# A change to a kernel

A Trainium2 kernel in raw Bass. Each change is traced through the code before it is run; then its result is given, and at the end why.

## The inputs

From the reference program:

~~~python
D_MODEL = 1024
BATCH = 1
SEQ = 512
DEPTH = 2
N_EVEN = (DEPTH + 1) // 2
N_ODD = DEPTH // 2
NORM_EPS = 1e-6
D_FF = 4 * D_MODEL
LRU_WIDTH = D_MODEL // 2
LRU_BLOCKS = 8
LRU_BLOCK = LRU_WIDTH // LRU_BLOCKS
CONV_WIDTH = 4
LRU_C = 8.0
RWKV_WIDTH = D_MODEL // 2
RWKV_HEAD = 64
RWKV_HEADS = RWKV_WIDTH // RWKV_HEAD
DECAY_LORA = 64
AAA_LORA = 64
GATE_LORA = 128
RWKV_LN_EPS = 64e-5
RWKV_COLS = 3 * RWKV_WIDTH + DECAY_LORA + AAA_LORA + GATE_LORA
AB_IN = 2 * LRU_WIDTH + RWKV_COLS
RET_HEADS = 4
RET_QK = D_MODEL
RET_V = 2 * D_MODEL
RET_DK = RET_QK // RET_HEADS
RET_DV = RET_V // RET_HEADS
RET_CHUNK = 128
RET_EPS = 1e-6
ROPE_BASE = 10000.0
RET_IN = 2 * RET_QK + 2 * RET_V
kernel_name = "hybrid_rglru_rwkv7_retention_trunk"
~~~

The reference program's inputs, by name, type and shape:

~~~text
x: float32 [1, 512, 1024]
norm_mix_pre: float32 [2, 1024]
norm_mix_post: float32 [2, 1024]
norm_ffn_pre: float32 [2, 1024]
norm_ffn_post: float32 [2, 1024]
ffn_w_in: float32 [2, 1024, 4096]
ffn_w_out: float32 [2, 4096, 1024]
ab_w_in: float32 [1, 1024, 2816]
ab_w_out: float32 [1, 1024, 1024]
lru_conv_w: float32 [1, 4, 512]
lru_conv_b: float32 [1, 512]
lru_wa: float32 [1, 8, 64, 64]
lru_ba: float32 [1, 512]
lru_wx: float32 [1, 8, 64, 64]
lru_bx: float32 [1, 512]
lru_lambda: float32 [1, 512]
rwkv_mu: float32 [1, 1792]
rwkv_w0: float32 [1, 512]
rwkv_w2: float32 [1, 64, 512]
rwkv_a0: float32 [1, 512]
rwkv_a2: float32 [1, 64, 512]
rwkv_g2: float32 [1, 128, 512]
rwkv_k_k: float32 [1, 512]
rwkv_k_a: float32 [1, 512]
rwkv_r_k: float32 [1, 512]
rwkv_ln_w: float32 [1, 512]
rwkv_ln_b: float32 [1, 512]
ret_w_in: float32 [1, 1024, 6144]
ret_w_out: float32 [1, 2048, 1024]
~~~

## The kernel

This version passes the check below. Parts that the changes do not touch are left out, as marked.

~~~python
from contextlib import ExitStack
import numpy as np
import concourse.bass as bass
from concourse import mybir
F32 = mybir.dt.float32
F32R = mybir.dt.float32r
ALU = mybir.AluOpType
ACT = mybir.ActivationFunctionType
P = 128
D = 1024
T = 512
KT = D // P
TT = T // P
FF = 4 * D
EPS = 1e-6
C = 64
NCH = T // C
PAIRS = 4
LRU_C = 8.0
LN_EPS = 64e-5
EXP_HALF = float(np.exp(-0.5))
RET_HEADS = 4
RET_DV = 512
CHUNK = 2048
RING = 3
QUARTERS = 4
def in_chunk(pair):
    return 4 * pair if pair else 1
def out_chunk(pair):
    return 7 + 4 * pair if pair + 1 < PAIRS else 16
AG_CHUNKS = [in_chunk(pair) + 2 for pair in range(PAIRS)]
FFN0_CHUNK = 17
RET_CHUNK0 = FFN0_CHUNK + 8 * QUARTERS
RET_AT = [RET_CHUNK0 + c for c in (0, 6, 14, 22)]
RET_LAST = RET_HEADS - 1
FFN1_CHUNK = RET_CHUNK0 + 8 * RET_HEADS
ALL_CHUNKS = FFN1_CHUNK + 8 * QUARTERS
V_NORM = 0
V_MU_LORA = 2 * 4 * KT
V_LAM = V_MU_LORA + 2
V_MIX = V_LAM + PAIRS
V_ONE = V_MIX + 3 * PAIRS
NVEC = V_ONE + 1
P_W2A2, P_G2, P_WA, P_WX, P_VEC = 0, 128, 256, 320, 384
(Q_W0, Q_A0, Q_KK, Q_KA, Q_RK, Q_CW, _, _, _, Q_CB, Q_BA, Q_BX, Q_LNW,
 Q_LNB) = range(P_VEC, P_VEC + 14)
NPAIR = P_VEC + 14
K_EYE, K_EYE2, K_HEAD1, K_HEADS = 0, 128, 192, 194
K_D16T, K_D16, K_O, K_LT, K_LE = (322 + 64 * i for i in range(5))
K_RESET = 322 + 64 * 5
NCONST = K_RESET + T
R_COS, R_SIN, R_DECAY = 0, T, 2 * T
NRET = 2 * T + RET_HEADS * T
SERIES = {
    "low_rank_products": "lin_w lin_a lin_g",
    "key_norms": "kk_sum kk_spread rk_sum",
# ... lines 57 to 63 stand in the diff
    "head_squares": "ys yc_sq ln_root",
    "copied_by_act": "m2_s z_by_token m4_s m4_ts e4_s v_by_token dt_s x2_s po_s yz_s yx_s k_by_token t1z_s b_by_token w1_s",
    "lru_factors": "lru_r lru_i lru_tanh lru_a lru_root gelu",
    "summed_by_dve": "nn nt o nt_n m2_ts arb m4_i e2_s azk m8_i ark po_ts ipt ip2 t1x_s w2_s g_s q_s",
    "unit_added_by_pool": "nt_i e1",
    "key_vectors": "cumlog cumlog_before k_factor kk_floor k_new kd_ready kk_inv rd_ready rk_ready pc_ready kk_ready "
                   "z_ready b_plain b_ready bonus",
    "lru_steps": "lru_iu lru_scale lru_drive lru_h ya_ready",
    "head_outputs": "yc ln_inv yn y_affine y_bonus yb_ready",
}
SERIES_OF = {name: (group, k, len(names.split())) for group, names in SERIES.items()
             for k, name in enumerate(names.split())}
def constants():
    c = np.zeros((P, NCONST), np.float32)
    row, col = np.arange(P)[:, None] % C, np.arange(C)[None, :]
    c[:, K_EYE:K_EYE + P] = np.eye(P)
    c[:, K_EYE2:K_EYE2 + C] = row == col
    head = np.arange(P) // C
    c[:, K_HEAD1:K_HEAD1 + 2] = head[:, None] == np.arange(2)[None, :]
    c[:, K_HEADS:K_HEADS + P] = head[:, None] == head[None, :]
    for at, r, k in ((K_D16T, col, row), (K_D16, row, col)):
        c[:, at:at + C] = (r > k) & (r // 16 == k // 16)
    c[:, K_O:K_O + C] = (row > col) & (row // 16 != col // 16)
    c[:, K_LT:K_LT + C] = row < col
    c[:, K_LE:K_LE + C] = row <= col
    c[:, K_RESET:] = np.arange(T)[None, :] % C != 0
    r = np.zeros((P, NRET), np.float32)
    inv = (1.0 / (np.float32(10000.0) ** (np.arange(P, dtype=np.float32) / P))).astype(np.float32)
    ang = (inv[:, None] * np.arange(T, dtype=np.float32)[None, :]).astype(np.float32).astype(np.float64)
    r[:, R_COS:R_COS + T] = np.cos(ang)
    r[:, R_SIN:R_SIN + T] = np.sin(ang)
    rel = np.arange(T)[None, :] - np.arange(P)[:, None]
    for h in range(RET_HEADS):
        decay = np.exp(np.log1p(-2.0 ** (-5.0 - h)) * np.maximum(rel, 0)) / 16.0
        r[:, R_DECAY + h * T:R_DECAY + (h + 1) * T] = np.where(rel >= 0, decay, 0.0)
    return c, r
class Count:
    def __init__(self):
        self.n = [0] * 8
    def next(self, b):
        self.n[b] += 1
        return self.n[b]
    def now(self, b):
        return self.n[b]
def trunk_kernel(nc, x, weights, pairs, vectors, const, ret_const, last_gain, out):
    with ExitStack() as ctx:
        def sb(name, cols, dt=F32):
            return ctx.enter_context(nc.sbuf_tensor(name, [P] + (cols if isinstance(cols, list) else [cols]), dt))
        sems = {}
        def S(name):
            name = SERIES_OF.get(name, (name,))[0]
            if name not in sems:
                sems[name] = ctx.enter_context(nc.semaphore(name))
            return sems[name]
        def nth(name, n):
            if name not in SERIES_OF:
                return S(name), n
            _, place, size = SERIES_OF[name]
            return S(name), (n - 1) * size + place + 1
        h = sb("h", [KT, T])
        f_at = (nc.sbuf_base + 31) // 32 * 32
        f = sb("f", [KT, T])
        fT = nc.alloc_sbuf_tensor_at("fT", [P, TT, D], F32, offset=f_at)
        XH = sb("XH", [KT, T], F32R)
        XL = sb("XL", [KT, T], F32R)
        ring = (nc.sbuf_base + 31) // 32 * 32
        sb("ring", RING * 2 * CHUNK + 8)
        raw, WL, WH = [], [], []
        for i in range(RING):
            at = ring + i * 8 * CHUNK
            raw.append(nc.alloc_sbuf_tensor_at(f"raw{i}", [P, CHUNK], F32, offset=at))
            WL.append(nc.alloc_sbuf_tensor_at(f"WL{i}", [P, CHUNK], F32R, offset=at))
            WH.append(nc.alloc_sbuf_tensor_at(f"WH{i}", [P, CHUNK], F32R, offset=at + 4 * CHUNK))
        cst = sb("cst", NCONST)
        vec = sb("vec", NVEC)
        rB = sb("rB", T)
        small = sb("small", [4, TT])
        pre_root, pre_rstd, post_root, post_rstd = (small[:, i, :] for i in range(4))
        epsc = sb("epsc", 3)
        sp = sb("sp", [12, PAIRS])
        squares = sb("squares", [3, TT])
        ARENA = 88512
        start = nc.sbuf_base + (ring - nc.sbuf_base) % 2048
        sb("arena", (start - nc.sbuf_base + ARENA) // 4 + 8)
        class Place:
            def __init__(self, at=start):
                self.at = at
            def __call__(self, name, cols, dt=F32):
                cols = cols if isinstance(cols, list) else [cols]
                t = nc.alloc_sbuf_tensor_at(name, [P] + cols, dt, offset=self.at)
                self.at += (int(np.prod(cols)) * 4 + 31) // 32 * 32
                assert self.at <= start + ARENA, (name, self.at - start)
                return t
        norm = Place()
        sq, sums, hn = norm("sq", [KT, T]), norm("sums", [2, T]), norm("hn", [2, T])
# ... lines 159 to 173 stand in the diff
        kkm, kkroot, kkinv, lnroot, lninv, PC = (ab(n, 8) for n in
                                                 ("kkm", "kkroot", "kkinv", "lnroot", "lninv", "PC"))
        ffn = Place(NORM)
        AH, AL = ffn("AH", [KT, T], F32R), ffn("AL", [KT, T], F32R)
        relu, squared = ffn("relu", [2, T]), ffn("squared", [2, T])
        hT, gain_row = ffn("hT", [TT, D]), ffn("gain_row", D)
        uT = nc.alloc_sbuf_tensor_at("uT", [P, TT, D], F32, offset=start)
        gates = Place()
        sg, rt = gates("sg", [4, T]), gates("rt", [4, T])
        re = Place(NORM)
        qkH, qkL, qk, BH, BL, yv = ([] for _ in range(6))
        for i in range(2):
            at = re.at
            over = Place(at)
            qH, kH = over(f"qH{i}", [2, T], F32R), over(f"kH{i}", [2, T], F32R)
            qL, kL = over(f"qL{i}", [2, T], F32R), over(f"kL{i}", [2, T], F32R)
            over = Place(at + 16 * T)
            q, k = over(f"q{i}", [2, T]), over(f"k{i}", [2, T])
            qkH.append((qH, kH))
            qkL.append((qL, kL))
            qk.append((q, k))
            BH.append(re(f"BH{i}", [4, T], F32R))
            yv.append(nc.alloc_sbuf_tensor_at(f"yv{i}", [P, 4, T], F32, offset=re.at))
            BL.append(re(f"BL{i}", [4, T], F32R))
        VH = re("VH", [TT, T], F32R)
        VL = nc.alloc_sbuf_tensor_at("VL", [P, TT, T], F32R, offset=start + 16 * T)
        SC_AT, NSC = [0, 512, 896, 1152], 1280
        SH = re("SH", NSC, F32R)
        Sc = nc.alloc_sbuf_tensor_at("Sc", [P, NSC], F32, offset=re.at)
        SL = re("SL", NSC, F32R)
        rc = re("rc", NRET)
        ysq = hn
        twin = [ctx.enter_context(nc.psum_tensor(f"bank{2 * i}", [P, 2 * T], F32)) for i in range(4)]
        bank = [twin[i // 2][:, i % 2 * T:(i % 2 + 1) * T] for i in range(8)]
        eye = cst[:, K_EYE:K_EYE + P]
        eye2 = cst[:, K_EYE2:K_EYE2 + C]
        heads = cst[:, K_HEADS:K_HEADS + P]
        head1 = cst[:, K_HEAD1:K_HEAD1 + 2]
        ones1 = vec[:, NVEC - 1:NVEC]
        X = [(XH[:, kt, :], XL[:, kt, :]) for kt in range(KT)]
        A = [(AH[:, kt, :], AL[:, kt, :]) for kt in range(KT)]
        B = [[(BH[i][:, k, :], BL[i][:, k, :]) for k in range(4)] for i in range(2)]
        def chunked(t):
            return t[:].rearrange("p (c t) -> p c t", t=C)
        def table(k):
            return cst[:, k:k + C][:, None, :].to_broadcast([P, NCH, C])
        def gain(layer, kind, kt):
            i = V_NORM + (layer * 4 + kind) * KT + kt
            return vec[:, i:i + 1]
        def pv(q, pair):
            return pp[pair % 2][:, q:q + 1]
        def size(c):
            return CHUNK // 2 if c in AG_CHUNKS else CHUNK
        def first_half_hi(act, c):
            act.wait_ge(S(f"half_loaded{c}"), 16)
            nc.scalar.activation(WH[c][:, :CHUNK // 2], raw[c][:, :CHUNK // 2], ACT.Copy).then_inc(S("half_hi"), 1)
        def second_half_hi(act, c):
            act.wait_ge(S(f"raw_loaded{c}"), 16)
            nc.scalar.activation(WH[c][:, CHUNK // 2:], raw[c][:, CHUNK // 2:], ACT.Copy).then_inc(S("w_hi"), 1)
        def first_half_lo(dve, c):
            dve.wait_ge(S("half_hi"), c + 1)
# ... lines 235 to 257 left out
        def units(pe, use, banks, ws, xs, left=0, tile_ready=None, part=None):
# ... lines 259 to 348 left out
        def pre_sums_dve(dve, m):
            for i in range(3):
# ... lines 351 to 353 left out
                nc.vector.tensor_tensor(sum_a, sum_a if i else sq[:, 0, :], sq[:, 2 * i + 2, :],
                                        ALU.add).then_inc(S("hsq_sum_a"), 1)
        def pre_sums_pool(pool, m):
            for i in range(3):
# ... lines 358 to 360 left out
                nc.gpsimd.tensor_tensor(sum_b, sum_b if i else sq[:, 1, :], sq[:, 2 * i + 3, :],
                                        ALU.add).then_inc(S("hsq_sum_b"), 1)
# ... lines 363 to 365 left out
        def post_sum_pool(pool, m):
            for i in range(3):
# ... lines 368 to 370 left out
                nc.gpsimd.tensor_tensor(sum_a, sum_a if i else sq[:, 0, :], sq[:, 2 * i + 2, :],
                                        ALU.add).then_inc(S("fsq_sum_a"), 1)
        def post_sum_dve(dve, m, i):
# ... lines 374 to 376 left out
            nc.vector.tensor_tensor(sum_b, sum_b if i else sq[:, 1, :], sq[:, 2 * i + 3, :],
                                    ALU.add).then_inc(S("fsq_sum_b"), 1)
        def add_to_h(ops, kt):
            ops.tensor_tensor(h[:, kt, :], h[:, kt, :], hn[:, kt % 2, :],
                              ALU.add).then_inc(S("h_odd" if kt % 2 else "h_even"), 1)
# ... lines 382 to 400 left out
        def add_to_f(dve, use, b, m, first):
# ... lines 402 to 405 left out
            else:
                nc.vector.tensor_tensor(f[:, m, :], f[:, m, :], bank[b][:], ALU.add).then_inc(S(f"acc_free{b}"), 1)
# ... lines 408 to 458 left out
        def out_by_token_dve(dve, use, c, q):
            def part(x, t, n):
                return x[:, t, n * T:(n + 1) * T]
            def stored(t):
                dve.wait_ge(S("token_rstd"), t + 1)
                for n in range(2):
                    dve.wait_ge(S("token_term"), n * TT + t + 1)
                    nc.vector.scalar_tensor_tensor(part(hT, t, n), part(uT, t, n), post_rstd[:, t:t + 1], part(hT, t, n),
                                                   ALU.mult, ALU.add).then_inc(S("out_ready"), 1)
            for n, banks in enumerate(TOKEN_BANKS):
                split_lo(dve, c + 6 + 2 * n)
                for t, b in enumerate(banks):
# ... lines 471 to 474 left out
                    else:
                        nc.vector.tensor_tensor(part(fT, t, n), part(fT, t, n), bank[b][:],
                                                ALU.add).then_inc(S(f"acc_free{b}"), 1)
                    if q == QUARTERS - 1:
# ... lines 479 to 482 left out
                        if n:
                            dve.wait_ge(S("token_squares"), TT + t + 1)
                            nc.vector.tensor_tensor(squares[:, 2, t:t + 1], squares[:, 0, t:t + 1], squares[:, 1, t:t + 1],
                                                    ALU.add).then_inc(S("token_sum"), 1)
# ... lines 487 to 590 left out
        def in_unit(pe, use, name, pair, part=(0, KT)):
# ... lines 592 to 598 left out
        def in_evac(dve, use, name, pair):
# ... lines 600 to 605 left out
            dst = {"r": Ur[:, 1:], "k": Uk[:, 1:], "v": Uv[:, 1:], "ax": Uax[:, 3:], "ag": Uag[:]}[name]
# ... lines 607 to 627 left out
        def two_turned(pe, pr, lhsT, rhs, signal):
            for i, par, j in CH:
                rows, cols = ROWS[j], square(par, i)
                mm = pe.matmul(two_sums(pr, j, par, i), lhsT[rows, cols], rhs[rows, :, cols], start=True, stop=True)
            mm.then_inc(S(signal), 1)
# ... lines 633 to 641 left out
        def turned(pe, pr, lhsT, rhs, signal):
            for i, par, j in CH:
                rows, cols = ROWS[j], square(par, i)
                mm = pe.matmul(bank[2 * pr + j][ROWS[par], i * C:(i + 1) * C], lhsT[rows, cols], rhs[rows, cols],
                               start=True, stop=True)
            mm.then_inc(S(signal), 1)
# ... lines 648 to 652 left out
        def of_twin(pr, w=0):
            return twin[pr][:].rearrange("p (b x) -> p b x", b=2)[:, :, w * T // 2:(w + 1) * T // 2]
        def halves(t):
            return t[:].rearrange("p (b x) -> p b x", b=2)
        def blocks_of_twin(pr, w=0):
            return twin[pr][:].rearrange("p (b x t) -> p b x t", b=2, t=C)[:, :, w * NCH // 2:(w + 1) * NCH // 2, :]
        def blocks(t):
            return t[:].rearrange("p (b i t) -> p b i t", b=2, t=C)
        def by_parity(t):
            return t[:].rearrange("p (i b t) -> p b i t", b=2, t=C)
# ... lines 663 to 683 left out
        def out_units(pe, use, pair, ms=range(KT)):
# ... lines 685 to 696 left out
        def front_pe(pe, use, p):
            def need(*names):
                for name in names:
                    pe.wait_ge(*nth(name, p + 1))
# ... lines 701 to 703 left out
            def low_ranks():
                w = pp[p % 2]
                pe.wait_ge(S(f"pp_loaded{p % 2}"), 16 * (p // 2) + 16)
                pe.matmul(bank[3][:], w[0:C, P_W2A2:P_W2A2 + P], lora[0:C, :], start=True, stop=True).then_inc(S("lin_w"), 1)
                pe.matmul(bank[4][:], w[C:P, P_W2A2:P_W2A2 + P], lora[C:P, :], start=True, stop=True).then_inc(S("lin_a"), 1)
            if p == PAIRS:
# ... lines 710 to 714 left out
                head_sums(pe, 6, ARK, "y_var")
# ... lines 716 to 729 left out
            else:
# ... lines 731 to 735 left out
                head_sums(pe, 6, ARK, "y_var")
# ... lines 737 to 753 left out
            pe.matmul(bank[2][:], pp[p % 2][:, P_G2:P_G2 + P], gate_in[:], start=True, stop=True).then_inc(S("lin_g"), 1)
            in_unit(pe, use, "v", p)
            need("lru_in", "decay_rate", "iclr")
            pe.wait_ge(S("gate_blocks"), 4 * p + 4)
            pe.matmul(bank[3][:], BDa[:], lax[:], start=True, stop=True).then_inc(S("gate_r"), 1)
            pe.matmul(bank[4][:], BDx[:], lax[:], start=True, stop=True).then_inc(S("gate_i"), 1)
            in_unit(pe, use, "ag", p)
            if p in FILLED:
                out_units(pe, use, p - 1, range(4))
        def chunks_pe(pe, use, p):
            def need(*names):
                for name in names:
                    pe.wait_ge(*nth(name, p + 1))
            def between(n):
                if p in FILLED:
                    y, m, k = (p - 1) % 2, 4 + n // 2, n % 2
                    units(pe, use, [out_bank(m, p - 1)], [[wtile(out_chunk(p - 1), i, m * P, D) for i in range(2)]],
                          [(yH[y][:, i, :], yL[y][:, i, :]) for i in range(2)], part=(k, k + 1))
            need("z_ready", "b_ready", "kk_spread", "bonus")
            vectors_to_t(pe, 3, W[5], W[6], "azb", 0 if p in FILLED else 1)
            need("lru_i", "rd_ready")
            two_vectors_to_t(pe, 2, W[6], z_r, "azb_t")
            pe.wait_ge(S("acc_free1"), use.now(1))
            vectors_to_n(pe, 1, W[6], W[5], "azb_n")
            between(0)
            need("nn", "nt", "g_out", "lru_r")
            turned(pe, 1, W[0], W[1], "m2")
            need("o")
            turned(pe, 3, W[1], W[0], "m2_t")
            need("nt_n")
            by_token(pe, 1, W[5], "z_turned")
            between(1)
            need("m2_s", "m2_ts")
            turned(pe, 1, W[10], W[9], "m4")
            need("e1")
            two_turned(pe, 3, W[9], unit_squared, "e2")
            need("arb")
            two_vectors_to_t(pe, 2, W[7], z_r, "azk_t")
            need("m4_s", "m4_ts", "m4_i")
            turned(pe, 1, W[0], W[11], "m8")
            need("e2_s")
            turned(pe, 3, W[1], W[10], "e4")
            need("z_by_token")
            by_token(pe, 1, W[2], "v_turned")
            between(2)
            need("m8_i", "e4_s")
            turned(pe, 1, W[9], W[5], "e8")
            need("azk", "v_by_token")
            kept(pe, 1, W[8], Vt, "x2")
            need("dt_s")
            turned(pe, 3, W[2], O, "po")
            turned(pe, 1, O, W[2], "po_t")
            need("x2_s", "ark")
            two_turned(pe, 2, W[2], z_x, "yz")
            by_token(pe, 1, W[7], "k_turned")
            between(3)
            need("po_s", "po_ts")
            kept(pe, 6, W[0], W[1], "po2")
            need("yz_s", "ipt")
            kept(pe, 7, W[4], W[10], "t1z")
            need("yx_s")
            kept(pe, 2, W[4], W[11], "t1x")
# ... lines 816 to 829 stand in the diff
                rows = ROWS[par]
                for j in range(2):
                    cols = square(j, i)
                    if c < NCH - 1:
                        to = bank[1 + par][ROWS[j], i * C:(i + 1) * C]
                        pe.matmul(to, Bt[rows, cols], W[9][rows, cols], start=True, stop=False)
                        mm = pe.matmul(to, Kt[rows, cols], Vt[rows, cols], start=False, stop=(c == 0))
                if c == 0:
                    mm.then_inc(S("state_full"), 1)
                for j in range(2):
                    cols = square(j, i)
                    to = bank[6 + par][ROWS[j], i * C:(i + 1) * C]
                    pe.matmul(to, W[9][rows, cols], lax[rows, cols], start=True, stop=False)
                    mm = pe.matmul(to, Vt[rows, cols], ARK[rows, cols], start=False, stop=(c == 0))
                mm.then_inc(S("over_tokens"), 1)
            over_tokens(0)
            need("g_s")
            over_tokens(1)
            need("q_s")
            for c in range(1, NCH):
                i, par = c // 2, c % 2
                prev = slice((c - 1) * C, c * C)
                pe.wait_ge(S("over_tokens"), NCH * p + c + 1)
                pe.wait_ge(S("state"), (NCH - 1) * p + c)
                if c < NCH - 1:
                    for rows in ROWS:
                        mm = pe.matmul(bank[1 + par][rows, i * C:(i + 1) * C], W[11][rows, square(par, i)], W[3][rows, prev],
                                       start=False, stop=True)
                    mm.then_inc(S("state_full"), 1)
                for rows in ROWS:
                    mm = pe.matmul(bank[6 + par][rows, i * C:(i + 1) * C], W[3][rows, prev], W[10][rows, square(par, i)],
                                   start=False, stop=True)
                if c == 6 and p in FILLED:
                    mm.then_inc(S("chunk_left"), 1)
                if c < NCH - 1:
                    pe.wait_ge(S("over_tokens"), NCH * p + c + 1)
                    over_tokens(c + 1)
                if c in (3, 5):
                    between(6 + c // 4)
            mm.then_inc(S("y_heads"), 1)
        def front_act(act, use, p):
            def need(*names):
                for name in names:
                    act.wait_ge(*nth(name, p + 1))
            def was(*names):
                for name in names:
                    act.wait_ge(*nth(name, p))
            def evac(name, dst, b, ready, func=ACT.Copy, **kw):
                need(name)
                nc.scalar.activation(dst[:], bank[b][:], func, **kw).then_inc(S(ready), 1)
            if p:
                was("y_heads")
                nc.scalar.activation(by_parity(Zt), blocks_of_twin(3), ACT.Copy).then_inc(S("ys"), 1)
            if p < PAIRS:
                act.wait_ge(S(f"pp_loaded{p % 2}"), 16 * (p // 2) + 16)
                evac("lin_w", W[3], 3, "decay_rate", ACT.Sigmoid, bias=pv(Q_W0, p))
                evac("lin_a", W[4], 4, "iclr", ACT.Sigmoid, bias=pv(Q_A0, p))
            if p:
                was("yc")
                nc.scalar.activation(ARK[:], Vt[:], ACT.Square).then_inc(S("yc_sq"), 1)
# ... lines 890 to 901 left out
                if p:
                    need("k_mixed")
                    nc.scalar.activation(W[7][:], W[1][:], ACT.Square, scale=pv(Q_KK, p)).then_inc(S("kk_sq"), 1)
                need("kk_floor")
                nc.scalar.activation(kkroot[:], kkm[:], ACT.Sqrt).then_inc(S("kk_root"), 1)
                if p:
                    split_hi(act, 4 * p + 2)
            if p:
                was("yb_ready")
                nc.scalar.activation(yH[(p - 1) % 2][:, 1, :], Zt[:], ACT.Copy).then_inc(S("yb_hi"), 1)
            if p < PAIRS:
                split_hi(act, 4 * p + 3)
                if p:
                    was("yb_ready")
                evac("lin_g", gout, 2, "g_out")
                evac("gate_r", ARB, 3, "lru_r", ACT.Sigmoid, bias=pv(Q_BA, p))
                evac("gate_i", Bt, 4, "lru_i", ACT.Sigmoid, bias=pv(Q_BX, p))
                need("lru_r")
                nc.scalar.activation(Kt[:], ARB[:], ACT.Tanh, scale=sp[:, 10, p:p + 1]).then_inc(S("lru_tanh"), 1)
                need("lru_tanh")
                nc.scalar.activation(ARB[:], ARB[:], ACT.Exp, scale=sp[:, 11, p:p + 1]).then_inc(S("lru_a"), 1)
                nc.scalar.activation(Kt[:], Kt[:], ACT.Sqrt).then_inc(S("lru_root"), 1)
                need("lru_scale")
                nc.scalar.activation(Uag[:], Uag[:], ACT.Gelu_apprx_tanh).then_inc(S("gelu"), 1)
                if p in FILLED:
                    ya_high(act, p)
                    split_hi(act, 4 * p + 4)
        FILLED = range(1, LAST)
        def ya_high(act, p):
            act.wait_ge(*nth("ya_ready", p + 1))
            nc.scalar.activation(yH[p % 2][:, 0, :], Bt[:], ACT.Copy).then_inc(S("ya_hi"), 1)
        def chunks_act(act, use, p):
            def need(*names):
                for name in names:
                    act.wait_ge(*nth(name, p + 1))
            def evac(name, dst, pr, ready):
                need(name)
                nc.scalar.activation(halves(dst), of_twin(pr), ACT.Copy).then_inc(S(ready), 1)
            def evac_bank(name, dst, b, ready):
                need(name)
                nc.scalar.activation(dst[:], bank[b], ACT.Copy).then_inc(S(ready), 1)
            def evac_tokens(name, dst, b, ready):
                need(name)
                nc.scalar.activation(blocks(dst), by_parity(bank[b]), ACT.Copy).then_inc(S(ready), 1)
            evac("m2", W[9], 1, "m2_s")
            evac_tokens("z_turned", Zt, 1, "z_by_token")
            evac("m4", W[11], 1, "m4_s")
            need("e2")
            nc.scalar.activation(halves(W[0]), of_twin(3, 1), ACT.Copy).then_inc(S("m4_ts"), 1)
            need("azk_t")
            evac("e4", W[5], 3, "e4_s")
            evac_tokens("v_turned", Vt, 1, "v_by_token")
            evac("e8", W[2], 1, "dt_s")
            evac_bank("x2", X2, 1, "x2_s")
            evac("po", W[0], 3, "po_s")
            if p not in FILLED:
                ya_high(act, p)
            evac("yz", W[10], 2, "yz_s")
            nc.scalar.activation(halves(W[11]), of_twin(2, 1), ACT.Copy).then_inc(S("yx_s"), 1)
            need("ya_lo")
# ... lines 962 to 968 stand in the diff
        MIXES = {"k": (Uk, W[1], 1), "r": (Ur, W[0], 0), "v": (Uv, W[2], 2)}
        def shift_mix(dve, p, name):
            U, dst, k = MIXES[name]
            mu = V_MIX + k * PAIRS + p
            nc.vector.tensor_tensor(mixdiff[:], U[:, 0:T], U[:, 1:T + 1], ALU.subtract).then_inc(S(name + "_diff"), 1)
            dve.wait_ge(S(name + "_diff"), p + 1)
            nc.vector.scalar_tensor_tensor(dst[:], mixdiff[:], vec[:, mu:mu + 1], U[:, 1:T + 1], ALU.mult,
                                           ALU.add).then_inc(S(name + "_mixed"), 1)
        def front_dve(dve, use, p):
            def need(*names):
                for name in names:
                    dve.wait_ge(*nth(name, p + 1))
            def was(*names):
                for name in names:
                    dve.wait_ge(*nth(name, p))
            def conv():
                nc.vector.tensor_scalar(lax[:], Uax[:, 0:T], pv(Q_CW, p), pv(Q_CB, p), ALU.mult, ALU.add).then_inc(S("conv"), 1)
                for k in range(1, 4):
                    dve.wait_ge(S("conv"), 3 * p + k)
                    nc.vector.scalar_tensor_tensor(lax[:], Uax[:, k:k + T], pv(Q_CW + k, p), lax[:], ALU.mult,
                                                   ALU.add).then_inc(S("lru_in" if k == 3 else "conv"), 1)
            def normalized():
                was("ln_spread", "yc")
                nc.vector.tensor_tensor(O[:], Vt[:], bank[7][:], ALU.mult).then_inc(S("yn"), 1)
                was("yn")
                nc.vector.tensor_scalar(O[:], O[:], pv(Q_LNW, p - 1), pv(Q_LNB, p - 1), ALU.mult,
                                        ALU.add).then_inc(S("y_affine"), 1)
                was("y_affine", "bonus")
                nc.vector.tensor_tensor(O[:], O[:], bonus[:], ALU.add).then_inc(S("y_bonus"), 1)
                was("y_bonus", "g_out")
                nc.vector.tensor_tensor(Zt[:], O[:], gout[:], ALU.mult).then_inc(S("yb_ready"), 1)
            def yb_low():
                was("yb_ready", "yb_hi")
                nc.vector.tensor_tensor(yL[(p - 1) % 2][:, 1, :], Zt[:], yH[(p - 1) % 2][:, 1, :],
                                        ALU.subtract).then_inc(S("yb_lo"), 1)
            def head_centred():
                was("ys", "y_sum")
                nc.vector.scalar_tensor_tensor(Vt[:], bank[5][:], -1.0 / C, Zt[:], ALU.mult,
                                               ALU.add).then_inc(S("yc"), 1)
            def head_inverse():
                was("ln_root")
                nc.vector.reciprocal(lninv[:], lnroot[:]).then_inc(S("ln_inv"), 1)
            def adds(*ms):
                for m in ms:
                    add_to_f(dve, use, out_bank(m, p - 1), m, p == 1)
            if p == PAIRS:
                last = [out_bank(m, LAST - 1) for m in range(KT)]
                for m in range(KT):
                    add_to_f(dve, use, last[m], m, False)
                    if m == 0:
                        head_centred()
                    if m == 2:
                        head_inverse()
                    if m == 3:
                        normalized()
                        yb_low()
                return
            if p:
                head_centred()
            else:
# ... lines 1029 to 1031 left out
            nc.vector.tensor_tensor_scan(W[5][:], cst[:, K_RESET:K_RESET + T], W[3][:], 0.0, ALU.mult,
                                         ALU.add).then_inc(S("cumlog"), 1)
# ... lines 1034 to 1036 left out
            nc.vector.tensor_scalar(X2[:], W[4][:], -1.0, pv(Q_KA, p), ALU.add, ALU.mult).then_inc(S("k_factor"), 1)
# ... lines 1038 to 1045 left out
            nc.vector.scalar_tensor_tensor(X2[:], X2[:], 1.0, W[1][:], ALU.add, ALU.mult).then_inc(S("k_new"), 1)
# ... lines 1047 to 1056 left out
            nc.vector.tensor_tensor(Rd[:], W[0][:], W[8][:], ALU.mult).then_inc(S("rd_ready"), 1)
# ... lines 1058 to 1088 left out
            nc.vector.tensor_tensor(Bt[:], Bt[:], lax[:], ALU.mult).then_inc(S("lru_iu"), 1)
            in_evac(dve, use, "ag", p)
            need("lru_a", "lru_root")
            nc.vector.scalar_tensor_tensor(Kt[:], ARB[:], 1.0, Kt[:], ALU.add, ALU.mult).then_inc(S("lru_scale"), 1)
# ... lines 1093 to 1098 left out
                ya_out(dve, p)
                adds(3)
                ya_low(dve, p)
        def lru_drive(dve, p):
            dve.wait_ge(*nth("lru_scale", p + 1))
            dve.wait_ge(*nth("lru_iu", p + 1))
            nc.vector.tensor_tensor(Kt[:], Kt[:], Bt[:], ALU.mult).then_inc(S("lru_drive"), 1)
        def lru_scan(dve, p):
            dve.wait_ge(*nth("lru_drive", p + 1))
            nc.vector.tensor_tensor_scan(Bt[:], ARB[:], Kt[:], 0.0, ALU.mult, ALU.add).then_inc(S("lru_h"), 1)
        def ya_out(dve, p):
            dve.wait_ge(*nth("lru_h", p + 1))
            dve.wait_ge(*nth("gelu", p + 1))
            nc.vector.tensor_tensor(Bt[:], Bt[:], Uag[:], ALU.mult).then_inc(S("ya_ready"), 1)
        def ya_low(dve, p):
            dve.wait_ge(*nth("ya_hi", p + 1))
            nc.vector.tensor_tensor(yL[p % 2][:, 0, :], Bt[:], yH[p % 2][:, 0, :], ALU.subtract).then_inc(S("ya_lo"), 1)
        def chunks_dve(dve, use, p):
            def need(*names):
                for name in names:
                    dve.wait_ge(*nth(name, p + 1))
            def masked(dst, pr, k, name, ready, w=0):
                need(name)
                nc.vector.tensor_tensor(blocks(dst), blocks_of_twin(pr, w), table4(k), ALU.mult).then_inc(S(ready), 1)
            def unit_added(dst, pr, name, ready):
                need(name)
                nc.vector.tensor_tensor(blocks(dst), blocks_of_twin(pr), table4(K_EYE2), ALU.add).then_inc(S(ready), 1)
            def copied(dst, pr, name, ready):
                need(name)
                nc.vector.tensor_copy(halves(dst), of_twin(pr)).then_inc(S(ready), 1)
            def add(m):
                if p in FILLED:
                    add_to_f(dve, use, out_bank(m, p - 1), m, p == 1)
            masked(W[1], 3, K_D16, "azb", "nn")
            masked(W[0], 2, K_D16T, "azb_t", "nt")
            masked(O, 3, K_O, "azb", "o")
            need("azb_n")
            nc.vector.tensor_tensor(chunked(W[4]), chunked(bank[1]), table(K_D16T), ALU.mult).then_inc(S("nt_n"), 1)
            copied(W[10], 3, "m2_t", "m2_ts")
            need("lru_iu")
            masked(lax, 2, K_LE, "azb_t", "arb", 1)
            need("m4_s")
            unit_added(W[1], 1, "m4", "m4_i")
            need("m4_ts", "nt_i", "e2")
            nc.vector.tensor_tensor(blocks(W[10]), blocks_of_twin(3), blocks(W[3]), ALU.add).then_inc(S("e2_s"), 1)
            masked(W[8], 2, K_LT, "azk_t", "azk")
            add(4)
            unit_added(W[9], 1, "m8", "m8_i")
            masked(ARK, 2, K_LE, "azk_t", "ark", 1)
            if p in FILLED:
                split_lo(dve, 4 * p + 4)
            else:
                lru_drive(dve, p)
                lru_scan(dve, p)
                ya_out(dve, p)
            copied(W[1], 1, "po_t", "po_ts")
            unit_added(W[4], 1, "po_t", "ipt")
            add(5)
            if p not in FILLED:
                ya_low(dve, p)
            need("po2")
# ... lines 1160 to 1169 stand in the diff
                nc.vector.tensor_scalar(W[3][:, c * C:(c + 1) * C], bank[1 + c % 2][:, c // 2 * C:(c // 2 + 1) * C],
                                        PC[:, c:c + 1], None, ALU.mult).then_inc(S("state"), 1)
                if c == 1:
                    add(6)
            add(7)
            if p not in FILLED:
                split_lo(dve, 4 * p + 4)
            if p:
                split_lo(dve, 4 * p + 5)
        def chunks_pool(pool, p):
            pool.wait_ge(*nth("nt", p + 1))
            nc.gpsimd.tensor_tensor(chunked(W[3]), chunked(W[0]), table(K_EYE2), ALU.add).then_inc(S("nt_i"), 1)
            pool.wait_ge(*nth("nt_n", p + 1))
            nc.gpsimd.tensor_tensor(chunked(W[4]), chunked(W[4]), table(K_EYE2), ALU.add).then_inc(S("e1"), 1)
        def front_pool(pool, p):
            if p and p + 1 < PAIRS:
                pool.wait_ge(*nth("y_affine", p))
                pool.dma_start(pp[(p + 1) % 2][:], pairs[p + 1]).then_inc(S(f"pp_loaded{(p + 1) % 2}"), 16)
        def mixers_ab(eng, use, front, chunks):
            for p in range(PAIRS):
                front(eng, use, p)
                chunks(eng, use, p)
            front(eng, use, PAIRS)
        def last_out_pe(pe, use):
            post_norm_pe(pe, 0)
        def last_out_act(act, use):
            for m in range(KT):
                square_f(act, 0, m, use, out_bank(m, LAST))
            split_hi(act, FFN0_CHUNK + 1)
            post_root_act(act, 0)
        def last_out_dve(dve, use):
            for m in range(KT):
                add_to_f(dve, use, out_bank(m, LAST), m, False)
                if m in (4, 6):
                    post_sum_dve(dve, 0, m // 2 - 2)
            split_lo(dve, FFN0_CHUNK + 1)
        def ab_uses(use):
            for j in range(2):
                use.next(j)
            for p in range(PAIRS):
                for name in UNITS:
                    use.next(in_bank(name, p))
                for m in range(KT if p else 0):
                    use.next(out_bank(m, p - 1))
        def ret_out_banks(hd):
            return [2, 3, 4, 5, 0, 1, 6, 7] if hd == RET_LAST else [2, 3, 4, 5] * 2
        def ret_pe(pe, use, m):
            for hd in range(RET_HEADS):
                n4 = 4 * hd
                c = RET_AT[hd]
                qH, kH = qkH[hd % 2]
                qL, kL = qkL[hd % 2]
                cols = [columns(c, 0), columns(c, 1), columns(c + 1, 0), columns(c + 1, 1)]
                if hd == 0:
                    chunk_ready(pe, c + 1)
                    ready = x_tiles(pe, m)
                    units(pe, use, [0, 1, 6, 7], cols, X, 1, ready, (0, 6))
                    pre_sums_pe(pe, m)
                    units(pe, use, [0, 1, 6, 7], cols, X, 0, ready, (6, 7))
                    pre_spread_pe(pe, m)
                    units(pe, use, [0, 1, 6, 7], cols, X, 0, ready, (7, 8))
# ... lines 1231 to 1380 left out
        def ret_dve(dve, use, m):
# ... lines 1382 to 1387 left out
            for hd in range(RET_HEADS):
# ... lines 1389 to 1398 left out
                for i, dst in enumerate(qk[here]):
# ... lines 1400 to 1413 left out
                    nc.vector.tensor_tensor(dst[:, 1, :], rt[:, 2, :], rt[:, 3, :], ALU.add).then_inc(S("qk_rotated"), 1)
# ... lines 1415 to 1507 left out
        def _(pool):
# ... lines 1509 to 1520 left out
            for m in range(3):
# ... lines 1522 to 1529 left out
                if m == 1:
                    for hd in range(RET_HEADS):
                        pool.wait_ge(S("ysq_ready"), 4 * hd + 2)
                        nc.gpsimd.tensor_tensor(sum_a, ysq[:, 0, :], ysq[:, 1, :], ALU.add).then_inc(S("ysq_summed"), 1)
                        pool.wait_ge(S("ysq_ready"), 4 * hd + 3)
                        pool.wait_ge(S("ysq_summed"), 2 * hd + 1)
                        nc.gpsimd.tensor_tensor(sum_a, sum_a, ysq[:, 0, :], ALU.add).then_inc(S("ysq_summed"), 1)
# ... lines 1537 to 1556 left out
        def _(act):
# ... lines 1558 to 1577 left out
            nc.scalar.activation(lora[0:C, :], lora[0:C, :], ACT.Tanh).then_inc(S("lora_ready"), 1)
            act.wait_ge(S("lora_mixed"), 2)
            nc.scalar.activation(gate_in[:], gate_in[:], ACT.Sigmoid).then_inc(S("lora_ready"), 1)
# ... lines 1581 to 1594 left out
        def _(dve):
# ... lines 1596 to 1607 left out
            def power_step(k):
                step(V.scalar_tensor_tensor(sp[:, 7, :], sp[:, 7, :], 1.0 / k, sp[:, 6, :], ALU.add, ALU.mult))
            dve.wait_ge(S("sp_exp"), 1)
            step(V.tensor_scalar(sp[:, 3, :], sp[:, 2, :], 2.0, None, ALU.add))
# ... lines 1612 to 1621 left out
            step(V.scalar_tensor_tensor(sp[:, 8, :], sp[:, 7, :], 1.0, sp[:, 5, :], ALU.add, ALU.mult))
            first_half_lo(dve, 0)
            dve.wait_ge(S("sp_max"), 1)
            step(V.scalar_tensor_tensor(sp[:, 9, :], sp[:, 8, :], 2.0, sp[:, 0, :], ALU.mult, ALU.add))
# ... lines 1626 to 1635 left out
            V.tensor_tensor(sum_a, sum_a, sum_b, ALU.add).then_inc(S("hsq_first"), 1)
# ... lines 1637 to 1641 left out
            for j, (U, dst) in enumerate(((Ur, lora), (Uk, gate_in))):
# ... lines 1643 to 1650 left out
                V.scalar_tensor_tensor(dst[:], mixdiff[:], vec[:, V_MU_LORA + j:V_MU_LORA + j + 1], U[:, 1:T + 1],
                                       ALU.mult, ALU.add).then_inc(S("lora_mixed"), 1)
# ... lines 1653 to 1671 left out
def weight_stream(a):
# ... lines 1673 to 1692 left out
    def mlp(layer):
        w1, w2 = a["ffn_w_in"][layer], a["ffn_w_out"][layer]
        for q in range(QUARTERS):
            for j in range(4):
                chunks.append(tile_rows(w1, every, s(q * D + j * 2 * P, 2 * P)))
            for j in range(4):
                if layer:
                    chunks.append(tile_rows(w2, s(q * D + j % 2 * T, T), s(j // 2 * T, T)))
                else:
                    chunks.append(tile_rows(w2, s(q * D, D), s(j * 2 * P, 2 * P)))
# ... lines 1703 to 1758 left out
~~~

## The check

Each version is built for the chip and then run in the instruction-level simulator with its race detector on. The run must end, and the outputs must be finite and agree with the reference within bounds. A version can fail by a data race, a semaphore race, a deadlock, NaN or inf, wrong values, a read of memory that it has not written, or a refusal by the build. The simulator fills memory that was never written with NaN and refuses most reads of bytes that still belong to an earlier tile. The race detector takes semaphore waits and drains, with what follows from them, as order. Queue order serves between TensorE's matmuls and transposes, except in the row-tile case below; on another engine it does not order a compute instruction's write after an earlier compute instruction's read, whatever the distance. It also counts as data races, when nothing orders them, two engines on one PSUM bank and 32-partition quadrant, reads included; two matmuls from different row tiles of one tiling mode into one bank and quadrant; and two Pool instructions in which different Q7 cores both read or both write the same 16 partitions, the cores being counted from each operand's start partition. A wait on an engine's compute instruction covers its earlier compute instructions. Most reads of SBUF or PSUM bytes last written under another tensor's name are refused, padding included.

## Change 1, to the kernel above

~~~diff
--- before.py
+++ after.py
@@ -57,7 +57,7 @@
     "head_norms": "y_sum y_var ln_spread",
     "gate_products": "gate_r gate_i",
     "chunk_products": "azb azb_t azb_n m2 m2_t z_turned m4 e2 azk_t m8 e4 v_turned e8 x2 po po_t yz k_turned po2 t1z t1x "
-                      "b_turned w1 w2 gg qq",
+                      "b_turned w gq",
     "low_rank_factors": "decay_rate iclr g_out",
     "decay_powers": "dec_inv dec dec_before",
     "key_roots": "kk_sq kk_root",
@@ -159,15 +159,18 @@
         sum_a, sum_b = sums[:, 0, :], sums[:, 1, :]
         NORM = norm.at
         ab = Place()
-        W = [ab(f"W{i}", T) if i not in (4, 5, 10) else None for i in range(12)]
+        W = [ab(f"W{i}", T) if i not in (0, 1, 4, 5, 10) else None for i in range(12)]
         unit_squared, z_r, z_x = ab("unit_squared", [2, T]), ab("z_r", [2, T]), ab("z_x", [2, T])
+        w_pair, b_a = ab("w_pair", [2, T]), ab("b_a", [2, T])
         W[4], W[10] = unit_squared[:, 0, :], unit_squared[:, 1, :]
+        W[0], W[1] = w_pair[:, 0, :], w_pair[:, 1, :]
+        Bt, lax = b_a[:, 0, :], b_a[:, 1, :]
         W[5], Rd = z_r[:, 0, :], z_r[:, 1, :]
         Zt, X2 = z_x[:, 0, :], z_x[:, 1, :]
         yH, yL = ([ab(f"{n}{i}", [2, T], F32R) for i in range(2)] for n in ("yH", "yL"))
-        Bt, Kt, Vt, ARB, ARK, O = (ab(n, T) for n in ("Bt", "Kt", "Vt", "ARB", "ARK", "O"))
+        Kt, Vt, ARB, ARK, O = (ab(n, T) for n in ("Kt", "Vt", "ARB", "ARK", "O"))
         bonus, gout, mixdiff = (ab(n, T) for n in ("bonus", "gout", "mixdiff"))
-        lora, gate_in, lax, Uag = (ab(n, T) for n in ("lora", "gate_in", "lax", "Uag"))
+        lora, gate_in, Uag = (ab(n, T) for n in ("lora", "gate_in", "Uag"))
         Ur, Uk, Uv, Uax = (ab(n, T + w) for n, w in (("Ur", 1), ("Uk", 1), ("Uv", 1), ("Uax", 3)))
         pp = [ab(f"pp{i}", NPAIR) for i in range(2)]
         BDa, BDx = ab("BDa", P), ab("BDx", P)
@@ -816,14 +819,11 @@
             need("k_by_token")
             by_token(pe, 1, W[6], "b_turned")
             between(4)
-            need("t1z_s", "ip2")
-            turned(pe, 2, W[8], W[0], "w1")
-            need("t1x_s")
-            turned(pe, 3, W[8], W[1], "w2")
+            need("t1z_s", "t1x_s", "ip2")
+            two_turned(pe, 3, W[8], w_pair, "w")
             between(5)
             need("w1_s", "b_by_token")
-            turned(pe, 1, W[7], Bt, "gg")
-            turned(pe, 2, W[7], lax, "qq")
+            two_turned(pe, 2, W[7], b_a, "gq")
             need("w2_s", "k_by_token")
             def over_tokens(c):
                 i, par = c // 2, c % 2
@@ -962,7 +962,7 @@
             evac_tokens("k_turned", Kt, 1, "k_by_token")
             evac_bank("t1z", W[0], 7, "t1z_s")
             evac_tokens("b_turned", Bt, 1, "b_by_token")
-            evac("w1", W[7], 2, "w1_s")
+            evac("w", W[7], 3, "w1_s")
             if p not in FILLED:
                 split_hi(act, 4 * p + 4)
             split_hi(act, 4 * p + 5)
@@ -1160,10 +1160,11 @@
             nc.vector.tensor_tensor(chunked(W[8]), chunked(bank[6]), table(K_EYE2), ALU.add).then_inc(S("ip2"), 1)
             need("t1x")
             nc.vector.tensor_copy(W[1][:], bank[2][:]).then_inc(S("t1x_s"), 1)
-            copied(W[9], 3, "w2", "w2_s")
-            unit_added(W[11], 1, "gg", "g_s")
-            need("qq", "rd_ready")
-            nc.vector.tensor_tensor(blocks(W[10]), by_parity(Rd), blocks_of_twin(2), ALU.add).then_inc(S("q_s"), 1)
+            need("w1_s")
+            nc.vector.tensor_copy(halves(W[9]), of_twin(3, 1)).then_inc(S("w2_s"), 1)
+            unit_added(W[11], 2, "gq", "g_s")
+            need("rd_ready")
+            nc.vector.tensor_tensor(blocks(W[10]), by_parity(Rd), blocks_of_twin(2, 1), ALU.add).then_inc(S("q_s"), 1)
             need("pc_ready")
             for c in range(NCH - 1):
                 dve.wait_ge(S("state_full"), (NCH - 1) * p + c + 1)
~~~

### Trace

1. Hunks in order.
- Hunk 1: in series `chunk_products`, `w1 w2 gg qq` become `w gq`, two fewer places.
- Hunk 2: W[0], W[1] become halves of `w_pair` [2,T]; Bt, lax become halves of `b_a` [2,T]; arena offsets move.
- Hunk 3 (PE): `two_turned(pe, 3, W[8], w_pair, "w")` on twin 3 (banks 6, 7) replaces w1 on twin 2 and w2 on twin 3; `two_turned(pe, 2, W[7], b_a, "gq")` on twin 2 (banks 4, 5) replaces gg on twin 1 and qq on twin 2.
- Hunk 4 (ACT): W[7] comes from twin 3 on `w`.
- Hunk 5 (DVE): W[9] comes from `of_twin(3, 1)` after `w1_s`; g from twin 2 half 0; q from twin 2 half 1.

2. Semaphore places. Does the PE's increment order still match the series? The PE signals po2, t1z, t1x, b_turned, w, gq, and the string ends `yz k_turned po2 t1z t1x b_turned w gq`. `SERIES_OF` takes its size from `len(names.split())`, so pair p's targets move consistently. ACT's `w1_s` is still the last of its series, after `b_by_token`. DVE still raises `t1x_s w2_s g_s q_s` in that order. A leftover wait on "gg" would create a semaphore nobody raises; the printed lines contain none, and some front lines are left out.

3. Arena space. Old: nine W tiles of 2048 bytes plus separate Bt and lax. New: seven W tiles, plus w_pair 4096 and b_a 4096. Two tiles and two tiles were swapped for two pairs, so the total is equal. In detail: W 0–14336, unit_squared –18432, z_r –22528, z_x –26624, w_pair –30720, b_a –34816, yH/yL –51200, Kt..O –61440, bonus/gout/mixdiff –67584, lora 67584, gate_in 69632, Uag 71680–73728. The old Uag also ran 71680–73728, so Ur onwards is where it was.

4. Moved bytes against the norm tiles. sq is 0–16384, sums 16384–20480, hn 20480–24576. Newly, W[4] lies on sq[7], W[10] on sum_a, W[5] on sum_b, Rd on hn[0] and Zt on hn[1]. Can one of these be written while the first norm still reads? W[3] and W[4] come from lin_w and lin_a, products of lora, which needs projected columns. W[5], Rd, X2 and Zt follow further down the same chain. The projected columns for lora are evacuated only after DVE's wait on `rb_ready`, which ends the first norm, so the order follows by semaphores. The lines that write hn are left out.

5. The far end. Does `square_f` overwrite sq, or the post norm overwrite hn, while Zt or W is still read? Zt's last readers are `yb_hi` and `yb_lo`; the output products of pair 3 consume their yH and yL; `add_to_f` follows those products, and the squares follow f. hn comes later, after the root. W[10] is last read by the c = 7 matmul, which precedes `y_heads`. yH at 34816 overlaps only the FFN's AH (24576–40960), whose values need the finished h. The moved bytes are therefore ordered on both sides as far as printed lines reach.

6. Names and first reads. W[0] and W[1] are now APs. `chunked(W[0])`, `halves(W[0])`, `blocks(W[1])` and `W[0][rows, cols]` all index the AP again, which is the form already used by W[4] and W[10]; AP slicing and `rearrange` support it. Bt's and lax's views all write and read under b_a. Before w, `evac_bank("t1z", W[0], 7, "t1z_s")` fills half 0 and `tensor_copy(W[1][:], bank[2][:])` fills half 1; the PE waits for both. Before gq, Bt is written by `b_by_token`, waited for, and lax by `arb`, waited for earlier at `need("arb")`. No byte lacks a writer.

7. Does w reach PSUM safely? Banks 6 and 7 held po2 and t1z. DVE's read of bank 6 signals `ip2`, ACT's read of bank 7 signals `t1z_s`, and w waits for both. The two row tiles: `rows = ROWS[j]`, and in `turned` the bank is `2 * pr + j`. The body of `two_sums` is left out, but it receives j in the same way, and e2's evacuation reads `of_twin(3, 1)` and `blocks_of_twin(3)` as two halves per bank. Each product is `start=True, stop=True`, so clearing the bits costs no open sum; the PSUM page of the Trainium skill says `first_mm` clears bits and not data.

8. Do halves match operands? w_pair half 0 is W[0] (t1z), formerly w1's operand, and ACT's `evac("w", W[7], 3, ...)` takes w=0. Half 1 is W[1], formerly w2's, and W[9] takes `of_twin(3, 1)`. b_a half 0 is Bt for g, read as `blocks_of_twin(2)` through `unit_added(W[11], 2, ...)`; half 1 is lax for q, read as `blocks_of_twin(2, 1)`. Both w halves put 256 columns per bank, and `halves(W[9])` is [P, 2, 256]. The values agree.

9. ACT and DVE both read banks 6 and 7 now. Could they collide? The PSUM page says reads against reads on one bank and quadrant collide. DVE has `need("w1_s")` before its copy, and `w1_s` fires on ACT's completion, so they are serial. DVE has no direct wait on w, but ACT waited for it, so the order follows.

10. Twin 2 for gq. Earlier contents yz and yx were read by ACT alone, with `need("yx_s")` on the PE before t1x. While DVE reads banks 4 and 5 for g and q, the PE runs `over_tokens(0)` on banks 1 and 6, then, after `g_s`, `over_tokens(1)` on 2 and 7. Bank 6 is free by `need("w2_s", ...)`, bank 1 by `b_by_token`, and bank 2 by t1x_s. `between(5)` uses `out_bank(6, p - 1)`, whose definition is left out; the change takes over no bank outside 4–7, which its predecessors used here too, and releases 2 and 3.

11. Write after read in SBUF. W[7] is written by ACT after w, which follows `k_turned`'s matmuls on the PE. W[9]'s old reader e8, W[10]'s t1z and W[11]'s t1x all precede w or gq on the PE. The next pair's W[0], W[1] writes on DVE come after `w1_s`, so after w's reads. Bt's replacement by b_turned still follows `need("ya_lo")`.

12. Deadlock for p = 0, 1 and 3. PE: b_turned, then w needs t1z_s, t1x_s, ip2. DVE raises ip2 and t1x_s before waiting on w1_s. ACT raises t1z_s, then b_by_token, then waits on w. The PE then needs w1_s for gq, and DVE waits for gq only after w2_s. With p not in FILLED, ACT's `ya_lo` wait is met by DVE's `ya_low` before po2. No circle appears.

13. Weighing. The riskiest new access is DVE's read of `of_twin(3, 1)` beside ACT's read of the same banks, closed by `need("w1_s")`. Next are the shifted overlaps of Rd and Zt with hn, ordered through the projection and output chains. What remains is left-out code that might name an old signal or touch the arena early. The forecast is a pass.

Verdict before the run: it passes the check (chance of passing: 86 in 100).

### Result

The version passed the check. It also gave the right result on a Trainium2 chip.

## Why change 1 passed

A near version failed with a data race:

~~~text
PsumBankConflict: PSUM bank conflict (core 0): DVE READ(bank6) and the earlier PE WRITE(bank6) both use PSUM bank 6, partitions 0-31, and nothing orders them: the earlier instruction is PE instruction #536 and engine DVE is only synchronized with PE instructions through #530.
Prior Instruction I-1141 :  PE Matmult out=[dt.float32@bank6_set:[[1024, 64], [1, 64]]] in=[dt.float32@ARK_81_set:[[512, 64], [1, 64]], dt.float32@Vt_79_set:[[512, 64], [1, 64]]] start_tensor_calc=False stop_tensor_calc=True tile_size=(64, 64) tile_position=(0, 0) 
[cut]
~~~

From that version to this one:

~~~diff
--- before.py
+++ after.py
@@ -821,8 +821,8 @@
             between(4)
             need("t1z_s", "t1x_s", "ip2")
-            two_turned(pe, 2, W[8], w_pair, "w")
+            two_turned(pe, 3, W[8], w_pair, "w")
             between(5)
             need("w1_s", "b_by_token")
-            two_turned(pe, 3, W[7], b_a, "gq")
+            two_turned(pe, 2, W[7], b_a, "gq")
             need("w2_s", "k_by_token")
             def over_tokens(c):
@@ -963,5 +963,5 @@
             evac_bank("t1z", W[0], 7, "t1z_s")
             evac_tokens("b_turned", Bt, 1, "b_by_token")
-            evac("w", W[7], 2, "w1_s")
+            evac("w", W[7], 3, "w1_s")
             if p not in FILLED:
                 split_hi(act, 4 * p + 4)
@@ -1162,8 +1162,8 @@
             nc.vector.tensor_copy(W[1][:], bank[2][:]).then_inc(S("t1x_s"), 1)
             need("w1_s")
-            nc.vector.tensor_copy(halves(W[9]), of_twin(2, 1)).then_inc(S("w2_s"), 1)
-            unit_added(W[11], 3, "gq", "g_s")
+            nc.vector.tensor_copy(halves(W[9]), of_twin(3, 1)).then_inc(S("w2_s"), 1)
+            unit_added(W[11], 2, "gq", "g_s")
             need("rd_ready")
-            nc.vector.tensor_tensor(blocks(W[10]), by_parity(Rd), blocks_of_twin(3, 1), ALU.add).then_inc(S("q_s"), 1)
+            nc.vector.tensor_tensor(blocks(W[10]), by_parity(Rd), blocks_of_twin(2, 1), ALU.add).then_inc(S("q_s"), 1)
             need("pc_ready")
             for c in range(NCH - 1):
~~~

The tightest place is bank 6. `over_tokens(0)` writes `bank[6 + par]`, bank 6 for c = 0, before `need("g_s")`; `over_tokens(1)` and the later calls follow that wait. So the last content of bank 6 read before `over_tokens(0)` must be covered by an earlier wait.

Here that content is w, on twin 3. ACT reads one half (`w1_s`), DVE the other (`w2_s`, after `need("w1_s")`), and PE passes `need("w2_s", "k_by_token")` first. gq sits on twin 2, banks 4 and 5, untouched by `over_tokens`.

The near version swapped the twins, `two_turned(pe, 3, W[7], b_a, "gq")`, so DVE read g and q from banks 6 and 7. Its `need("w2_s", ...)` then guarded twin 2, and nothing held PE back from bank 6.

The message fits. `over_tokens(0)` issues four state matmuls, then `W[9]` with `lax`, then `Vt` with `ARK`: the sixth after gq. 530 + 6 = 536, and the printed operands are ARK and Vt, so 530 is very likely gq's last matmul. Which DVE read is meant is not named; likely g's, `unit_added(W[11], 3, "gq", "g_s")`. The deciding rule, that two engines on one bank and quadrant must be ordered, stands in the message and on the PSUM page of the Trainium skill.

The trace in hindsight. Step 10 decided it: "Bank 6 is free by `need("w2_s", ...)`", with gq on banks 4 and 5, is the line the near version lost. Step 13 ranked the ACT and DVE reads of twin 3 higher, though the near failure lay between PE and DVE.

Step 5 is false in "yH at 34816 overlaps only the FFN's AH (24576–40960)". yH[1] runs 38912–43008 and so enters AL, 40960–57344; retention tiles such as BL0, 32768–40960, overlap too.

Steps 2, 4, 7 and 10 lean partly on left-out lines: front waits, writers of hn, `two_sums`, `out_bank`. The pass shows no fault arose from them in the simulator, and the chip gave the right result.

To carry over. When products move between PSUM banks, list the next matmul into each bank and check that a wait before it covers the last reader of the new occupant. A wait named for the old occupant does not move with the swap.
